# A change to a kernel

A Trainium2 kernel in Tile. Each change is traced through the code before it is run; then its result is given, and at the end why.

## The inputs

From the reference program:

~~~python
D_MODEL = 1024
BATCH = 1
SEQ = 512
DEPTH = 1
EPS = 1e-6
A_HEAD_DIM = 64
A_HEADS_PER_GROUP = 4
A_GROUPS = ((128, 1), (512, 4), (2048, 16))
A_HEADS = A_HEADS_PER_GROUP * len(A_GROUPS)
A_WIDTH = A_HEADS * A_HEAD_DIM
A_OUT = A_HEADS_PER_GROUP * A_HEAD_DIM
A_ROT_DIM = A_HEAD_DIM // 4
A_ROPE_THETA = 500000.0
B_HEADS = 8
B_NOPE = 64
B_ROPE = 32
B_QK = B_NOPE + B_ROPE
B_V = 64
B_Q_RANK = 512
B_KV_RANK = 256
B_ROPE_THETA = 10000.0
B_BLOCK = 128
B_OUT = B_HEADS * B_V
D_FF = 4 * D_MODEL
IN_A = 3 * A_WIDTH
IN_B = B_Q_RANK + B_KV_RANK + B_ROPE
IN_G = 2 * D_MODEL
IN_TOTAL = IN_A + IN_B + IN_G
CHUNK = 64
Q_BLOCK = 128
NEG_BIG = -1e30
EXP_CLIP = 60.0
D_MIX = D_MODEL
N_MIXERS = 4
GROUP_W = D_MIX // N_MIXERS
S5_CH = 16
S5_GROUPS = GROUP_W // S5_CH
S5_STATE = 64
S5_DT_MIN = 1e-3
S5_DT_MAX = 1e-1
HG_HEADS = 4
HG_DH = GROUP_W // HG_HEADS
FOX_HEADS = 4
FOX_DH = GROUP_W // FOX_HEADS
ML_HEADS = 4
ML_DH = GROUP_W // ML_HEADS
ML_CONV = 4
F32 = jnp.float32
def setup_inputs(seed=0):
    out = dict(first_inputs(seed))
    for name, value in second_inputs(seed + 1).items():
        if name != "x":
            out[name + "_2"] = value
    return out
def setup_inputs(seed=0):
    import zlib
    import numpy as np
    out = dict(_drawn_inputs(seed))
    spreads = {}
    factors = {'b_gate': 7.981,
     's5_lambda_re_2': 64.0,
     's5_c_re_2': 2.726,
     'mix_gain_2': 5.301,
     'ln_mix_pre_2': 3.481,
     'ln_mix_post_2': 4.694,
     'ln_ffn_pre_2': 4.369,
     'ln_ffn_post_2': 22.994,
     's5_b_re_2': 2.791,
     's5_b_im_2': 2.947,
     's5_c_im_2': 5.696}
    for name, (base, spread) in spreads.items():
        noise = np.random.default_rng([zlib.crc32(name.encode()), seed]).standard_normal(out[name].shape)
        drawn = base * np.exp(spread * noise) if base else spread * noise
        out[name] = jnp.asarray(drawn.astype(out[name].dtype))
    for name, factor in factors.items():
        out[name] = (out[name] * factor).astype(out[name].dtype)
    return out
~~~

## The kernel

This version passes the check below. Parts that the changes do not touch are left out, as marked.

~~~python
import math
from contextlib import ExitStack, contextmanager
import numpy as np
import concourse.bass as bass
import concourse.tile as tile
from concourse import mybir
from concourse._compat import with_exitstack
F32 = mybir.dt.float32
F32R = mybir.dt.float32r
BF16 = mybir.dt.bfloat16
U32 = mybir.dt.uint32
I32 = mybir.dt.int32
# ... lines 13 to 24 left out
def _units():
# ... lines 26 to 29 left out
    for g in range(3):
        for nm in ("q", "k", "v"):
# ... lines 32 to 34 left out
            for h, (k0, n) in enumerate(TMK[len(c)]):
                u[f"A{nm}{g}", h] = ("w_in", rows(k0, n), c)
# ... lines 37 to 101 left out
    c, s = np.cos(ang).astype(f), np.sin(ang).astype(f)
    return np.concatenate([c, c, -s, s], axis=1)
def _consts():
    c = {}
    c["ident"] = np.eye(128, dtype=np.float32)
    c["ones"] = np.ones((128, 128), np.float32)
    t = np.arange(128)
    c["tri"] = (t[:, None] <= t[None, :]).astype(np.float32)
    c["ropeA"] = np.concatenate(
        [_rope(_perm(g)[128 * j:128 * j + 128], 500000.0, 16) for g in range(2) for j in range(4)], 1)
    c["ropeB"] = np.concatenate([_rope(np.arange(128 * j, 128 * j + 128), 10000.0, 32) for j in range(4)], 1)
    c["ropeS"] = np.concatenate([_rope(_shift_tok(b), 10000.0, 32) for b in range(5)], 1)
    q = np.arange(128)[:, None]
    kk = np.arange(256)[None, :]
    k1 = kk[:, 0:128]
    ok = [abs(kk - q) <= 64, abs(kk - 64 - q) <= 64, abs(k1 - q) <= 64, (k1 - q) % 4 == 0, k1 <= q]
    ms = [np.where(o, 0.0, NEG) for o in ok]
    c["mask"] = np.concatenate(ms, 1).astype(np.float32)
    return c
CONSTS = _consts()
COFF = {}
_n = 0
for _k, _v in CONSTS.items():
    COFF[_k] = (_n, _v.shape[1])
    _n += _v.shape[1]
NCST = _n
P2 = {"lre": 8, "lim": 8, "ldt": 8, "bre": 128, "bim": 128, "cre": 128, "cim": 128, "d": 8, "gb": 12,
      "conv": 16, "wglu": 512}
P2OFF = {}
_n = 0
for _k, _c in P2.items():
    P2OFF[_k] = (_n, _c)
    _n += _c
NP2 = _n
def _hmasks():
    s = np.arange(128)[:, None] % 64
    t = np.arange(64)[None, :]
    m = [s == t]
    for L in (1, 2, 4, 8, 16, 32):
        m.append((s // (2 * L) == t // (2 * L)) & ((s // L) % 2 == 0) & ((t // L) % 2 == 1))
    return np.concatenate(m, 1).astype(np.uint32)
def pack(inp):
    inp = {k: np.asarray(v) for k, v in inp.items()}
    inp = {k: (v[0] if k.endswith("_2") else v) for k, v in inp.items()}
    wp = np.empty(WTOTAL, np.float32)
    for k, (w, r, c) in UNITS.items():
        a = inp[w]
        o = UOFF[k]
        n = 128 * len(r) * len(c)
        c0 = c[0]
        cs = slice(c0, c0 + len(c)) if c == list(range(c0, c0 + len(c))) else c
        blk = np.stack([a[i:i + 128][:, cs] for i in r], 1)
        wp[o:o + n] = blk.reshape(-1)
    pv = np.zeros((128, NPV), np.float32)
    for k, (o, n) in PV.items():
        pv[:, o:o + n] = inp[k].reshape(n, 128).T
    xT = np.ascontiguousarray(inp["x"].reshape(T, KD, 128).transpose(2, 1, 0))
    cst = np.concatenate([CONSTS[k] for k in COFF], 1)
    p2 = np.zeros((128, NP2), np.float32)
    def put(k, a):
        o, n = P2OFF[k]
        p2[0:a.shape[0], o:o + n] = a.reshape(a.shape[0], n)
    def gn(a):
        return a.reshape((8, 2) + a.shape[1:]).transpose((1, 2, 0) + tuple(range(3, a.ndim + 1))).reshape(
            (128, 8) + a.shape[2:])
    put("lre", gn(inp["s5_lambda_re_2"]))
    put("lim", gn(inp["s5_lambda_im_2"]))
    put("ldt", gn(np.broadcast_to(inp["s5_log_dt_2"][:, None], (16, 64))))
    put("bre", gn(inp["s5_b_re_2"]))
    put("bim", gn(inp["s5_b_im_2"]))
    put("cre", gn(inp["s5_c_re_2"].transpose(0, 2, 1)))
    put("cim", gn(inp["s5_c_im_2"].transpose(0, 2, 1)))
    put("d", np.ascontiguousarray(inp["s5_d_2"].reshape(8, 32).T))
    put("gb", np.broadcast_to(inp["gate_bias_2"][None, :], (128, 12)))
    put("conv", inp["mlstm_conv_w_2"].reshape(4, 4, 128).transpose(2, 1, 0))
    put("wglu", inp["s5_w_glu_2"].reshape(2, 128, 256).transpose(1, 0, 2))
    return {"xT": xT, "wp": wp, "pv": pv, "cst": np.ascontiguousarray(cst), "p2": p2, "hm": _hmasks()}
@with_exitstack
def program(ctx: ExitStack, tc: tile.TileContext, A, out):
    nc = tc.nc
# ... lines 182 to 188 stand in the diff
    gpool = ctx.enter_context(tc.tile_pool(name="glob", bufs=1))
    psum = ctx.enter_context(tc.tile_pool(name="ps", bufs=1, space=bass.MemoryType.PSUM))
    dram = ctx.enter_context(tc.tile_pool(name="scr", bufs=1, space=bass.MemoryType.DRAM))
    class CTX:
        pass
    @contextmanager
    def phase(name, **bufs):
        with ExitStack() as st:
            CTX.bufs = bufs
            for a, n in (("cp", "c"), ("sp", "s"), ("up", "u")):
                setattr(CTX, a, st.enter_context(tc.tile_pool(name=f"{n}_{name}", bufs=1, reuse_waits="tile")))
            yield
    def u(nm="u", dt=F32, tag="u"):
        if tag in GLOBAL:
            return gpool.tile([128, 512], dt, name=nm, tag=tag, bufs=GLOBAL[tag])
        return CTX.up.tile([128, 512], dt, name=nm, tag=tag, bufs=CTX.bufs[tag])
    def acc():
        return psum.tile([128, 512], F32, name="acc", tag="acc", bufs=4)
    def mps():
        return psum.tile([128, 512], F32, name="mps", tag="mps", bufs=2)
    def ops():
        return psum.tile([128, 512], F32, name="ops", tag="ops", bufs=2)
    def small(n, nm="s", bufs=8, p=128):
        return CTX.sp.tile([p, n], F32, name=nm, tag=f"s{nm}", bufs=bufs)
    pv = cp.tile([128, NPV], F32, name="pv")
    nc.scalar.dma_start(out=pv, in_=A["pv"])
    nr, nm_ = COFF["ropeA"][0], COFF["mask"][0]
    cst = cp.tile([128, nr], F32, name="cstt")
    def cv(k):
        o, n = COFF[k]
        return cst[:, o:o + n]
    ident, ones, tri = (cv(n) for n in ("ident", "ones", "tri"))
    identb = cp.tile([128, 128], BF16, name="identb")
    def pvc(k, i=0, n=1):
        o, _ = PV[k]
        return pv[:, o + i:o + i + n]
    def wload(keys, pieces=1, between=None, eng=DVE):
        tiles = []
        for key in keys:
            _, r, c = UNITS[key]
            n = len(r) * len(c)
            new = lambda nm, dt, bufs: wpool.tile([128, 1024], dt, name=nm, tag=nm, bufs=bufs)[:, 0:n]
            tiles.append((new("wraw", F32, WB[0]), new("whi", F32R, WB[1]), new("wlo", F32R, WB[1]),
                          UOFF[key], n, len(r)))
        for p in range(pieces):
            cut = lambda n: slice(p * n // pieces, (p + 1) * n // pieces)
            for raw, hi, lo, o, n, nk in tiles:
                nc.sync.dma_start(out=raw[:, cut(n)],
                                  in_=A["wp"][o:o + 128 * n].rearrange("(p n) -> p n", p=128)[:, cut(n)])
            if between is not None:
                between(p)
            for raw, hi, lo, o, n, nk in tiles:
                s = cut(n)
                ACT.copy(hi[:, s], raw[:, s])
                eng.tensor_tensor(lo[:, s], raw[:, s], hi.bitcast(F32)[:, s], op=OP.subtract)
        v = lambda t, nk: t.rearrange("p (k n) -> p k n", k=nk)
        return [(v(hi, nk), v(lo, nk)) for raw, hi, lo, o, n, nk in tiles]
    def wunit(*key):
        return wload([key[0] if len(key) == 1 else key])[0]
    def ktiles(units, col=0, n=128):
        return [(hi[:, k, col:col + n], lo[:, k, col:col + n]) for hi, lo in units for k in range(hi.shape[1])]
    def wtile(keys, eng=DVE):
        return ktiles([wload([key], eng=eng)[0] for key in keys])
    def wrows(nm, n, eng=DVE):
        return ktiles([wload([(nm, h)], eng=eng)[0] for h in range(len(TMK[n]))], 0, n)
    def mm3(ps, w, x, first, last):
        PE.matmul(ps, lhsT=w[0], rhs=x[0], start=first, stop=False)
        PE.matmul(ps, lhsT=w[0], rhs=x[1], start=False, stop=False)
        PE.matmul(ps, lhsT=w[1], rhs=x[0], start=False, stop=last)
    def split(src, scale=None, tag="u", nm="sp"):
        hi, lo = u(nm + "h", F32R, tag=tag), u(nm + "l", F32R, tag=tag)
        if scale is None:
            ACT.copy(hi, src)
            DVE.tensor_tensor(lo, src, hi.bitcast(F32), op=OP.subtract)
        else:
            ACT.activation(hi, src, AF.Copy, scale=scale)
            DVE.scalar_tensor_tensor(lo, src, scale, hi.bitcast(F32), op0=OP.mult, op1=OP.subtract)
        return hi, lo
    def last_pe():
        return next(i for i in reversed(nc.cur_bb.bb.instructions) if i.engine == mybir.EngineType.PE)
    ALL = slice(0, T)
    HALF = (slice(0, 256), slice(256, 512))
    def lin(ps, w, xs, ts=ALL, ks=None):
        n = len(xs)
        for k in ks or range(n):
            mm3(ps, w[k], (xs[k][0][:, ts], xs[k][1][:, ts]), k == 0, k == n - 1)
    def lin_fm(xs, keys, eng=DVE):
        ps = acc()
        lin(ps, wtile(keys, eng), xs)
        return ps
    @contextmanager
    def in_order(engine):
        ins = nc.cur_bb.bb.instructions
        mark = ins[-1]
        yield
        start = next(k for k in reversed(range(len(ins))) if ins[k] is mark) + 1
        prev = None
        for i in [i for i in ins[start:] if i.engine == engine]:
            if prev is not None:
                tc.add_manual_dep(i, prev.name, mybir.DependencyInfo(
                    mybir.DependencyClass.NoSync, mybir.DependencyReason.DATA), reason="in order")
            prev = i
    def woven(steps, hooks):
        with in_order(mybir.EngineType.PE):
            for i, st in enumerate(steps):
                st()
                if i + 1 in hooks:
                    hooks[i + 1]()
            for i in sorted(hooks):
                if i > len(steps):
                    hooks[i]()
    def layer(ms, keys, xs, sink, first=0, carry=None, last=0, post=None, nxt=None, ahead=(), late=None):
        n = len(xs)
        head, body, tail = ms[:first], ms[first:len(ms) - last], ms[len(ms) - last:]
        mm = lambda ps, w, k, ts: lambda: mm3(ps, w[k], (xs[k][0][:, ts], xs[k][1][:, ts]), k == 0, k == n - 1)
        if head:
            before, pre = carry
            A, B = head[:len(head) // 2], head[len(head) // 2:]
            half = lambda i: (ops if i in spare else acc)()[:, 0:256]
            spare = (4, 5, 10, 11)
            with in_order(mybir.EngineType.PE):
                ps, ws = {}, {}
                def run(ms, h, fresh, steps, hooks):
                    for m in ms:
                        if fresh:
                            ws[m] = wtile(keys(m), POOL)
                        ps[m, h] = half(len(ps))
                    for i, (k, m) in enumerate(steps):
# ... lines 317 to 328 stand in the diff
                    run(B, 0, True, by_m(B), {})
                else:
                    run(B[:1], 0, True, by_m(B[:1]), {})
                    before.apply(HALF[1], pre, pre.sums(HALF[0]), WEAVE[1])
                    run(B[1:], 0, True, by_m(B[1:]), {10: lambda: pre.spread(HALF[0])})
                sinks(head if pre.R else B, 0)
                run(B, 1, False, by_k(B), {})
                if not pre.R:
                    sinks(B, 1)
                run(A, 1, True, by_m(A), {3: lambda: each(pre.sums(HALF[1])), 13: lambda: pre.spread(HALF[1])}
                    if pre.R else {})
                sinks(head if pre.R else A, 1)
        if late is not None:
            late()
        for i, m in enumerate(body):
            if i < len(ahead):
                ps, w = ahead[i]
                lin(ps, w, xs, ks=range(n - 2, n))
            else:
                ps = lin_fm(xs, keys(m))
            sink(m, ps, ALL)
        if tail:
            ws = {m: wtile(keys(m)) for m in tail}
            pss = {m: acc() for m in tail}
            for m in tail:
# ... lines 354 to 360 stand in the diff
    class Fill:
        def __init__(self, lag=1):
            self.plan, self.later = [], [None] * lag
        def __call__(self, n=1):
            for _ in range(n):
                f = None
                while self.plan:
                    f = next(self.plan[0], 0)
                    if f != 0:
                        break
                    f = None
                    self.plan.pop(0)
                self.later.append(f)
                f = self.later.pop(0)
                if f is not None:
                    f()
    def lin_tm(ps, xs, pick, w, c0, n):
        K = len(xs)
        for k in range(K):
            wh, wl = w[k]
            xh, xl = pick(xs[k][0]), pick(xs[k][1])
            mm3(ps, (xh, xl), (wh[:, c0:c0 + n], wl[:, c0:c0 + n]), k == 0, k == K - 1)
    class SumSq:
        def __init__(self):
            self.t, self.seen, self.extra = None, set(), {}
        def add(self, src, ts=ALL, eng=None, keep=False):
            if self.t is None:
                self.t = gpool.tile([128, 512], F32, name="ss", tag="ss", bufs=3)
            n = (ts.start, ts.stop)
            if n == (0, T):
                if not self.seen:
                    self.seen = {(h.start, h.stop) for h in HALF}
                    ACT.activation(self.t, src, AF.Square)
                else:
                    for h in HALF:
                        self.add(src[:, h], h, eng)
            elif n not in self.seen:
                self.seen.add(n)
                ACT.activation(self.t[:, ts], src, AF.Square)
            else:
                s = gpool.tile([128, 256], F32, name="sq", tag="sq", bufs=4)
                ACT.activation(s, src, AF.Square)
                if keep:
                    self.extra.setdefault(ts.start, []).append(s)
                else:
                    (eng or DVE).tensor_tensor(self.t[:, ts], self.t[:, ts], s, op=OP.add)
        def sums(self, picks=None, ts=ALL):
            ps = mps()
            if picks is None:
                parts = []
                for h in HALF:
                    if ts.start <= h.start < ts.stop:
                        for t in (0, 128):
                            parts.append([self.t[:, h.start + t:h.start + t + 128]] +
                                         [e[:, t:t + 128] for e in self.extra.get(h.start, ())])
            else:
                parts = [[p(self.t)] for p in picks]
            for i, p in enumerate(parts):
                for n, a in enumerate(p):
                    PE.matmul(ps[0:a.shape[1], i:i + 1], lhsT=a, rhs=ones[:, 0:1], start=(n == 0),
                              stop=(n == len(p) - 1))
            return ps[:, 0:len(parts)]
    def each(steps):
        for _ in steps:
            pass
    def rsq(dst, src, n, pre=None):
        each(rsq_steps(dst, src, n, pre))
    def rsq_steps(dst, src, n, pre=None):
        m, c = dst.shape
        w = cp.tile([128, 64], F32, name="rsq", tag="rsq", bufs=3)
        x, y, t, d = (w[0:m, 16 * i:16 * i + c] for i in range(4))
        if pre is None:
            DVE.tensor_scalar(x, src, 1.0 / n, EPS, op0=OP.mult, op1=OP.add)
        else:
            for i in range(c):
                DVE.tensor_scalar(x[:, i:i + 1], src[:, i:i + 1], pre[1][:, i:i + 1], EPS, op0=OP.mult, op1=OP.add)
        yield
        DVE.tensor_scalar(d.bitcast(I32), x.bitcast(I32), -0.5, 1597463007.0, op0=OP.mult, op1=OP.add)
        DVE.tensor_scalar(y, x, -0.5, None, op0=OP.mult)
        yield
        for last in (False, False, True):
            if c > 4:
                DVE.tensor_tensor(t, d, d, op=OP.mult)
                yield
                DVE.tensor_tensor(t, t, y, op=OP.mult)
            else:
                for i in range(c):
                    e = slice(i, i + 1)
                    DVE.scalar_tensor_tensor(t[:, e], d[:, e], y[:, e], d[:, e], op0=OP.mult, op1=OP.mult)
            if last and pre is not None:
                DVE.tensor_tensor(d, d, pre[0], op=OP.mult)
            yield
            DVE.scalar_tensor_tensor(dst if last else d, t, 1.5, d, op0=OP.add, op1=OP.mult)
            yield
    def spread(r, n=4):
        ps = mps()
        for i in range(n):
            PE.matmul(ps[:, 128 * i:128 * i + 128], lhsT=r[:, i:i + 1].to_broadcast([128, 128]), rhs=ident,
                      start=True, stop=True)
        return ps
    class Post:
        def __init__(self, gk, old, new, pre=None):
            self.gk, self.old, self.new, self.pre, self.ss = gk, old, new, pre, SumSq()
            self.ys = [u("y", tag="h") for _ in range(8)]
        def sink(self, m, ps, ts, part=None):
            y = self.ys[m][:, ts]
            if part is None:
                ACT.copy(y, ps)
            else:
                DVE.tensor_tensor(y, ps, part, op=OP.add)
            self.ss.add(ps if part is None else y, ts, POOL, keep=(m == 7))
        def sums(self, ts):
            j0, n = ts.start // 128, (ts.stop - ts.start) // 128
            self.r = r = cp.tile([128, 4], F32, name="rpost", tag="rpost", bufs=4)[:, 0:n]
            sums = self.ss.sums(ts=ts)
            if self.pre is None:
                yield from rsq_steps(r, sums, D)
            else:
                p = self.pre[:, j0:j0 + n]
                q = cp.tile([128, 4], F32, name="rpost2", tag="rpost2", bufs=2)[:, 0:n]
                DVE.scalar_tensor_tensor(q, p, 1.0 / D, p, op0=OP.mult, op1=OP.mult)
                yield from rsq_steps(r, sums, D, (p, q))
        def spread(self, ts):
            self.R = spread(self.r, 2)[:, 0:256]
        def apply(self, ts, nxt, steps=(), at=0):
            ys = [y[:, ts] for y in self.ys]
            hs = []
            for m in (0, 4):
                h = gpool.tile([128, 4, 256], F32, name="hr", tag="hr", bufs=2)
                nc.sync.dma_start(out=h, in_=self.old[:, m:m + 4, ts])
                hs += [h[:, i] for i in range(4)]
            todo = []
            for m in range(10):
                if m < 8:
                    todo.append(lambda m=m: DVE.tensor_tensor(ys[m], ys[m], self.R, op=OP.mult))
                if 1 <= m < 9:
                    todo.append(lambda m=m: self.add(m - 1, ts, ys[m - 1], hs[m - 1], nxt))
                if m >= 2 and nxt is not None:
                    todo.append(lambda m=m: nxt.low(self.ys[m - 2], m - 2, ts))
            steps = iter(steps)
            with in_order(mybir.EngineType.DVE):
                for i, f in enumerate(todo):
                    f()
                    if i >= at:
                        next(steps, None)
                each(steps)
            if nxt is not None and ts.start:
                for m in range(8):
                    nc.sync.dma_start(out=self.new[:, m, :], in_=self.ys[m])
        def add(self, m, ts, y, h, nxt):
            DVE.scalar_tensor_tensor(y, y, pvc(self.gk, m), h, op0=OP.mult, op1=OP.add)
            if nxt is not None:
                nxt.high(self.ys[m], m, ts)
            else:
                nc.sync.dma_start(out=self.new[:, m, ts], in_=y)
    class Pre:
        def __init__(self, gk):
            self.gk, self.ss = gk, SumSq()
            self.xs = [(u("xh", F32R, tag="xs"), u("xl", F32R, tag="xs")) for _ in range(KD)]
            self.r = cp.tile([128, 4], F32, name=f"r_{gk}")
# ... lines 521 to 527 stand in the diff
                                     op0=OP.mult, op1=OP.subtract)
        def rows(self):
            self.R = u("R")
        def sums(self, ts):
            yield from rsq_steps(self.r[:, ts.start // 128:ts.stop // 128], self.ss.sums(ts=ts), D)
        def spread(self, ts):
            ACT.copy(self.R[:, ts], spread(self.r[:, ts.start // 128:ts.stop // 128], 2)[:, 0:256])
    def rope(X, tab, rot, eng):
        m, h = X.shape[0:2]
        half = rot // 2
        t = small(256, "rope", 2)[0:m]
        t1 = t[:, 0:h * rot].rearrange("p (h r) -> p h r", h=h)
        t2 = t[:, h * rot:2 * h * rot].rearrange("p (h r) -> p h r", h=h)
        b = lambda a: a[:, None, :].to_broadcast([m, h, a.shape[1]])
        eng.tensor_tensor(t1, X, b(tab[:, 0:rot]), op=OP.mult)
        eng.tensor_tensor(t2[:, :, 0:half], X[:, :, half:rot], b(tab[:, rot:rot + half]), op=OP.mult)
        eng.tensor_tensor(t2[:, :, half:rot], X[:, :, 0:half], b(tab[:, rot + half:2 * rot]), op=OP.mult)
        eng.tensor_tensor(X, t1, t2, op=OP.add)
    def tokpick(g, j):
        if g == 0:
            return lambda a: a[:, 128 * j:128 * j + 128]
        return lambda a: a[:, j:T:4]
    def mix1(new):
        H = [u("H", tag="h") for _ in range(KD)]
        ropes = CTX.cp.tile([128, nm_ - nr], F32, name="ropes")
        maskb = CTX.cp.tile([128, 768], BF16, name="maskb")
        def rp(k, i, n):
            o = COFF[k][0] - nr + i * n
            return ropes[:, o:o + n]
        xs = []
        ssx = SumSq()
        def inputs(p):
            for k in (2 * p, 2 * p + 1):
                nc.sync.dma_start(out=H[k], in_=A["xT"][:, k, :])
                xs.append(split(H[k], pvc("norm_mix_pre", k), tag="xs", nm="x"))
        NZ = 3
        ws = [ktiles([w]) for w in wload([("Bz", m) for m in range(NZ)], 4, inputs)]
        nc.sync.dma_start(out=cst, in_=A["cst"][:, 0:nr])
        nc.sync.dma_start(out=ropes, in_=A["cst"][:, nr:nm_])
        nc.gpsimd.dma_start(out=maskb, in_=A["cst"][:, nm_:nm_ + 768])
        POOL.tensor_copy(identb, ident)
        zp = [acc() for _ in range(NZ)]
        for k in range(KD):
            for m in range(NZ):
                mm3(zp[m], ws[m][k], xs[k], k == 0, k == KD - 1)
        zs, ssz = [], [SumSq(), SumSq()]
        def zsink(m, ps):
            sc = pvc("mla_q_norm", m) if m < 4 else pvc("mla_kv_norm", m - 4)
            zs.append(split(ps, sc, nm="z", tag="z"))
            ssz[m // 4].add(ps)
        for k in range(KD):
            ssx.add(H[k])
        for m in range(NZ):
            zsink(m, zp[m])
        for m in range(NZ, 6):
            zsink(m, lin_fm(xs, [("Bz", m)]))
        def shpick(b):
            lo, hi = max(128 * b - 64, 0), min(128 * b + 64, T)
            return lambda a: a[:, lo:hi]
        picks = [tokpick(g, j) for g in range(2) for j in range(4)] + [shpick(b) for b in range(5)]
        rps = ssx.sums(picks)
        r_tm = CTX.cp.tile([128, 13], F32, name="r_tm")
        rsq(r_tm[:, 0:8], rps[:, 0:8], D)
        rsq(r_tm[0:64, 8:13:4], rps[0:64, 8:13:4], D)
        rsq(r_tm[:, 9:12], rps[:, 9:12], D)
        RX = u("RX")
        ACT.copy(RX, spread(r_tm))
        zps = mps()
        for c in range(2):
            for j in range(4):
                PE.matmul(zps[:, 4 * c + j:4 * c + j + 1], lhsT=ssz[c].t[:, 128 * j:128 * j + 128],
                          rhs=ones[:, 0:1], start=True, stop=True)
        rho = CTX.cp.tile([128, 8], F32, name="rho")
        r2 = small(4, "r2", 1)
        DVE.tensor_tensor(r2, r_tm[:, 0:4], r_tm[:, 0:4], op=OP.mult)
        for c in range(2):
            q = rho[:, 4 * c:4 * c + 4]
            DVE.tensor_tensor(q, zps[:, 4 * c:4 * c + 4], r2, op=OP.mult)
            rsq(q, q, (512, 256)[c])
            DVE.tensor_tensor(q, q, r_tm[:, 0:4], op=OP.mult)
# ... lines 608 to 610 left out
        for m in range(8):
# ... lines 612 to 621 left out
            POOL.tensor_tensor(ta, ta, tb, op=OP.add)
            mix.append(split(ta, 0.5, tag="g", nm="mx"))
        po = Post("norm_mix_post", A["xT"], new)
        pre = Pre("norm_mlp_pre")
        layer(list(range(8)), lambda m: [("out", m)], mix, po.sink, last=TAIL, post=po, nxt=pre)
        return po, pre
    def mixers1(xs, zs, r_tm, rho, RX, rp, maskb, shpick):
# ... lines 629 to 632 left out
        def proj_v(g):
# ... lines 634 to 636 left out
            for j in range(5 if g == 0 else 4):
# ... lines 638 to 647 left out
                if g == 0:
                    kp = small(32, "kp", 3)
                    ACT.activation(kp[0:m], ps[0:m, 256:288], AF.Copy, scale=r_tm[0:m, rc:rc + 1])
                    rope(kp[0:m, None, :], rp("ropeS", j, 64)[0:m], 32, POOL)
# ... lines 652 to 656 left out
        def proj_qk(g, nm):
            us = wrows(f"A{nm}{g}", 256)
            res = QKV[g][nm] = [u(f"{nm}T", tag="g"), u(f"{nm}T", tag="g")]
            tps = {}
            for j in range(4):
# ... lines 662 to 667 left out
                rope(t.rearrange("p (h d) -> p h d", h=4)[:, :, 0:16], rp("ropeA", 4 * (g > 0) + j, 32), 16, POOL)
# ... lines 669 to 689 left out
        def rows_b():
            DVE.tensor_scalar(rq, rho[:, 0:4], sB, None, op0=OP.mult)
            ACT.copy(RK, spread(rho[:, 4:8]))
# ... lines 693 to 809 left out
        def weights_a():
# ... lines 811 to 830 left out
            for (g, jp), o in OG.items():
                x = 4 * (g > 0) + 2 * jp
                ov = o.rearrange("p (j h d) -> p j h d", j=2, h=4)
                POOL.tensor_tensor(ov, ov, w[:, x:x + 2, g, :, None].to_broadcast([128, 2, 4, 64]), op=OP.mult)
# ... lines 835 to 948 left out
    def groups(sizes, tiles, xs, sink, carry, down, hid, post, nxt, between=()):
        n0 = 0
        lead = 0
        part = add_part(post)
        for g, n in enumerate(sizes):
# ... lines 954 to 961 left out
            layer(list(range(8)), lambda m: [down(m, g)], [hid[m] for m in ms],
                  lambda m, ps, ts: part(g, last, m, ps, ts), last=TAIL if last else 0, post=post, nxt=nxt)
# ... lines 964 to 974 left out
    def ffn1(carry, old, new, between):
# ... lines 976 to 978 left out
        def sink(key, ps, ts):
# ... lines 980 to 986 left out
            POOL.tensor_tensor(a, a, a, op=OP.mult)
            DVE.tensor_tensor(lo, a, hi.bitcast(F32), op=OP.subtract)
        def stats():
            DVE.tensor_scalar(r2, pre.ss.sums(), 1.0 / D, EPS, op0=OP.mult, op1=OP.add)
# ... lines 991 to 997 left out
    def cmul(re, im, ar, ai, br, bi, t, eng=POOL):
# ... lines 999 to 1004 left out
    class S5:
        def scalars(self):
            n5 = P2OFF["gb"][0]
            self.p2 = p2 = CTX.cp.tile([128, n5], F32, name="p2")
            nc.scalar.dma_start(out=p2, in_=A["p2"][:, 0:n5])
# ... lines 1010 to 1074 left out
        def maps(self, hb):
# ... lines 1076 to 1080 left out
            for t in VP + CP + [C0]:
                POOL.memset(t, 0.0)
            def pad(dst, i, src, neg=False):
                d = dst.rearrange("p (b i e q) -> p b i e q", b=4, i=4, e=2)
                for e in range(2):
                    r = slice(64 * e, 64 * e + 64)
                    POOL.tensor_scalar(d[r, :, i, e, :], src[r], -1.0 if neg else 1.0, 0.0, op0=OP.mult, op1=OP.add)
# ... lines 1088 to 1130 left out
            POOL.memset(self.TM[hb], 0.0)
# ... lines 1132 to 1135 left out
        def tables(self):
            f = lambda t: t.rearrange("p (b c) -> p b c", b=4)
            cur = self.ph[1]
            for hb in range(2):
                self.RH[hb] = u("rh", tag="g")
                for c in range(2):
                    self.CT[c][hb] = u("ct", tag="g")
                    POOL.memset(f(self.CT[c][hb])[:, :, 0:1], 1.0 - c)
                DVE.tensor_copy(f(self.RH[hb]), self.rho4[:, 4 * hb:4 * hb + 4, None].to_broadcast([128, 4, 128]))
                POOL.memset(f(self.RH[hb])[:, :, 0:1], 0.0)
# ... lines 1146 to 1157 left out
    def mix2(carry, old, new, s5):
        o2, ow = P2OFF["gb"][0], P2OFF["wglu"][0]
        p2, wglu = CTX.cp.tile([128, ow - o2], F32, name="p2b"), u("wglu")
        nc.gpsimd.dma_start(out=p2, in_=A["p2"][:, o2:ow])
        nc.gpsimd.dma_start(out=wglu, in_=A["p2"][:, ow:ow + 512])
        causal = CTX.cp.tile([128, 128], BF16, name="causal")
        nc.gpsimd.dma_start(out=causal, in_=A["cst"][:, nm_ + 768:nm_ + 896])
        hm = u("hm", U32)[:, 0:448]
        nc.gpsimd.dma_start(out=hm, in_=A["hm"])
        one256 = CTX.cp.tile([128, 256], F32, name="one256")
        POOL.memset(one256, 1.0)
# ... lines 1169 to 1186 left out
        layer(list(range(8)), lambda m: [("out2", m)], Y, po.sink, ahead=ahead, late=lambda: NC.end(1),
              last=TAIL, post=po, nxt=nxt)
        return po, nxt
    def mixers2(xs, rt, rh, RX, first, s5, p2, pc, wglu, causal, hm, one256):
# ... lines 1191 to 1226 left out
        def s5_in(hb):
# ... lines 1228 to 1240 left out
            POOL.tensor_tensor(t[0], t[0], t[1], op=OP.add)
            POOL.tensor_tensor(t[2], t[2], t[3], op=OP.subtract)
# ... lines 1243 to 1249 left out
            for x in X:
                POOL.memset(f4(x)[:, :, 0:1], 0.0)
            POOL.tensor_tensor(f4(X[0])[:, :, 1:128], f4(t[0])[:, :, 0:127], f4(t[2])[:, :, 0:127], op=OP.subtract)
            POOL.tensor_tensor(f4(X[1])[:, :, 1:128], f4(t[1])[:, :, 0:127], f4(t[3])[:, :, 0:127], op=OP.add)
# ... lines 1254 to 1279 left out
        def s5_norm():
            r = small(4, "r5", 1)
            rsq(r, ssa.sums(), 4 * 256)
            return r
        def s5_end(r):
            RA = spread(r)
# ... lines 1286 to 1305 left out
        def decay(m):
# ... lines 1307 to 1314 left out
            POOL.tensor_tensor(w, w, l1, op=OP.subtract)
# ... lines 1316 to 1327 left out
        def coarse(m):
            b64[m] = hscan(m, 64)
            for L in (256, 128, 64):
# ... lines 1331 to 1337 left out
                POOL.tensor_tensor(e4[:, :, 0], b4[:, :, 0], end[:, :, None].to_broadcast([128, n, L]),
# ... lines 1339 to 1358 left out
        def gates_1():
# ... lines 1360 to 1365 left out
            POOL.memset(FC, 0.0)
# ... lines 1367 to 1414 left out
        def mv_sink(j, ps):
            POOL.memset(MV[j][:, :, 64:65], 1.0)
# ... lines 1417 to 1426 left out
        def fox_sink(nm):
            r1, r2, sg, sc = {"fq": (64, 96, 1.0, 0.125), "fk": (96, 64, -1.0, 1.0)}[nm]
            def sink(m, ps):
                for e in range(2):
# ... lines 1431 to 1433 left out
                    POOL.memset(t[64:97], 0.0)
                    DVE.scalar_tensor_tensor(t[0:64], ps[rr], sc, RX[rr], op0=OP.mult, op1=OP.mult)
                    ACT.activation(t[r1:r1 + 1], Frow[32 * h:32 * h + 1], AF.Copy, scale=sg)
                    POOL.memset(t[r2:r2 + 1], 1.0)
# ... lines 1438 to 1520 left out
        def level(L):
            o_ = []
            for m in range(2):
# ... lines 1524 to 1528 left out
                POOL.tensor_tensor(v3(E), v3(b64[m]), ref, op=OP.subtract)
# ... lines 1530 to 1536 left out
        class Headnorm:
# ... lines 1538 to 1555 left out
            def end(self, i):
# ... lines 1557 to 1561 left out
                for a in range(2):
                    g = pvc("mix_gain_2", self.gi + a)
                    hi, lo = (x[:, HALF[i]] for x in self.res[a])
# ... lines 1565 to 1573 left out
        def d_scores(h, ncm, blocks, ST):
            m, e = h // 2, h % 2
            rr = slice(64 * e, 64 * e + 64)
            for i in blocks:
# ... lines 1578 to 1587 left out
                POOL.affine_select(out=E[:, 0:128], in_=E[:, 0:128], pattern=[[1, 128]], compare_op=OP.is_ge,
# ... lines 1589 to 1636 left out
        plan.extend([tm("hi", hi_sink, 268, POOL), tm("mv", mv_sink, 256, POOL), tm("fv", fv_sink, 256, POOL)])
# ... lines 1638 to 1712 left out
        POOL.memset(half, 0.5)
# ... lines 1714 to 1775 left out
    def ffn2(carry, old, new):
# ... lines 1777 to 1798 left out
        po.spread(HALF[1])
        po.apply(HALF[1], None)
# ... lines 1801 to 1823 left out
~~~

## The check

Each version is built for the chip and then run in the instruction-level simulator with its race detector on. The run must end, and the outputs must be finite and agree with the reference within bounds. A version can fail by a data race, a semaphore race, a deadlock, NaN or inf, wrong values, a read of memory that it has not written, or a refusal by the build. The simulator fills memory that was never written with NaN and refuses most reads of bytes that still belong to an earlier tile. Tile gives a tile its slot at its first write; tiles of one tag take their slots in the order in which the code first writes them, while other ready work may be reordered; a deadlock over slots is found when the kernel is built.

## Change 1, to the kernel above

~~~diff
--- before.py
+++ after.py
@@ -182,7 +182,7 @@
     PE, ACT, DVE, POOL = nc.tensor, nc.scalar, nc.vector, nc.gpsimd
     GLOBAL = {"xs": 16, "h": 8, "g": 18}
     WB = (3, 5)
-    WEAVE = (6, 8)
+    WEAVE = (12, 3)
     HEAD, TAIL = 6, 3
     cp = ctx.enter_context(tc.tile_pool(name="cst", bufs=1))
     wpool = ctx.enter_context(tc.tile_pool(name="w", bufs=1))
@@ -317,12 +317,15 @@
                         mm(ps[m, h], ws[m], k, HALF[h])()
                         if i + 1 in hooks:
                             hooks[i + 1]()
+                    for i in sorted(hooks):
+                        if i > len(steps):
+                            hooks[i]()
                 def sinks(ms, h):
                     for m in ms:
                         sink(m, ps[m, h], HALF[h])
                 by_k = lambda ms: [(k, m) for k in range(n) for m in ms]
                 by_m = lambda ms: [(k, m) for m in ms for k in range(n)]
-                run(A, 0, True, by_k(A), {20: lambda: before.spread(HALF[1])})
+                run(A, 0, True, by_k(A), {22: lambda: before.spread(HALF[1])})
                 if not pre.R:
                     before.apply(HALF[1], pre)
                     sinks(A, 0)
@@ -354,7 +357,7 @@
                 lin(pss[m][:, HALF[0]], ws[m], xs, HALF[0])
                 sink(m, pss[m][:, HALF[0]], HALF[0])
             woven([mm(pss[m][:, HALF[1]], ws[m], k, HALF[1]) for m in tail for k in range(n)],
-                  {3: lambda: each(post.sums(HALF[0])), 13: lambda: post.spread(HALF[0])})
+                  {6: lambda: each(post.sums(HALF[0])), 15: lambda: post.spread(HALF[0])})
             for m in tail:
                 sink(m, pss[m][:, HALF[1]], HALF[1])
             post.apply(HALF[0], nxt, post.sums(HALF[1]), WEAVE[0])
@@ -521,7 +524,7 @@
             self.R = None
         def high(self, h, k, ts):
             ACT.activation(self.xs[k][0][:, ts], h[:, ts], AF.Copy, scale=pvc(self.gk, k))
-            self.ss.add(h[:, ts], ts, POOL, keep=(k >= 6))
+            self.ss.add(h[:, ts], ts, POOL, keep=(k >= 7))
         def low(self, h, k, ts):
             hi, lo = self.xs[k]
             DVE.scalar_tensor_tensor(lo[:, ts], h[:, ts], pvc(self.gk, k), hi.bitcast(F32)[:, ts],
~~~

### Trace

1. Hunks in order.
 - `WEAVE = (6, 8)` becomes `(12, 3)`: the todo index where rsq steps start between DVE operations in `Post.apply`. It touches tags `mps`, `sq`, `rsq`, `rpost`, among others.
 - `run` gains a loop firing hooks with `i > len(steps)`; the first A run spreads at 22, not 20.
 - The tail `woven` hooks move from 3/13 to 6/15.
 - `Pre.high` keeps only k = 7 in `extra`, so the k = 6 square goes through a POOL add into `self.t`. Tag `sq`, bufs=4.

2. Does every hook fire exactly once? `Pre.xs` has KD = 8 entries and HEAD = 6 suggests three m per half. `by_k(A)` then has 24 steps, so 22 fires inside the loop. `run(B[1:], ...)` has 16 steps with its hook at 10; `run(A, 1, ...)` has at least 24 with hooks at 3 and 13. The in-loop test reaches `i + 1 == len(steps)`, and the new loop takes only `i > len(steps)`, so the two are disjoint. `woven` already holds the same leftover loop, so tail hooks 6 and 15 fire for any step count, in order.

3. Is `r` ready for the spread at 22? `before.spread(HALF[1])` reads `self.r`, rebound by `post.sums(HALF[1])` at its first `next`. That generator goes into `post.apply(HALF[0], nxt, ..., WEAVE[0])`. With `nxt`, todo holds 8 multiplies, 8 adds and 8 lows, 24 entries. From i = 12 to 23 there are 12 `next` calls. With c = 2, `rsq_steps` yields 1 + 1 + 3·2 = 8 times, so 9 calls finish it. With `nxt` None todo has 16 entries and 4 calls; `each(steps)` drains the rest. All of `r` is written, in the code, before any spread.

4. Does the later start strand an `sq` slot? The Post keeps its m = 7 square of HALF[1] until the sums matmuls. Todo order is mul0; mul1, add0; mul2, add1, low0; mul3, add2, low1; mul4, add3, low2; mul5 at 12, add4 at 13. `nxt.high` for k = 0 writes `t` directly (`elif n not in self.seen`), so k = 1, 2, 3 take three `sq` tiles before 12. Kept plus three is four, exactly `bufs=4`. The fourth new tile, at 13, follows the sums matmuls emitted by the first `next` at 12. Even strict rotation onto the kept slot therefore waits only for earlier code. The fit is exact, without a cycle.

5. Does starting at 3 read incomplete sums? `before.apply(HALF[1], pre, pre.sums(HALF[0]), WEAVE[1])` sums `t[:, 0:256]` and `extra[0]`. All eight HALF[0] `high` calls belong to the preceding apply. The first HALF[1] `high` is add0 at i = 2 and writes `t[:, 256:512]`, disjoint columns. The kept HALF[0] tile is released by the sums at 3, before k = 1 takes its `sq` at 4.

6. Can the DVE chain and PE chain now wait on each other? DVE at 3 waits for the PE sums, which by `in_order(PE)` follow the B[:1] matmuls. Those need HALF[0] of `xs`, finished by the previous apply, and weights whose low parts POOL makes. POOL's HALF[0] square adds depend on ACT and earlier DVE work. The multiplies at 0 to 2 need `self.R`, whose spread at step 22 precedes B. Nothing waits on a DVE entry after 3, so the earlier point costs only stall time.

7. `mps` has two slots. In apply HALF[0], R takes one and sums(HALF[1]) the other; the spread at 22 needs one released by DVE reads already emitted. In apply HALF[1], R and sums(HALF[0]) hold both; `pre.spread(HALF[0])` at hook 10 follows the whole apply, so both readers precede it. In the tail, sums at 6 and spread at 15 keep their order, and HALF[0] sinks precede `woven`. The matmuls between write `acc`, another tag.

8. Keep at 7: each `parts` entry now has two operands; `start=(n == 0)` and `stop=(n == len(p) - 1)` follow the length. Each column's group closes before the next `start`, so the clearing of the bank's bits, which the Trainium skill's PSUM page describes, costs nothing. The k = 6 square is added by `POOL.tensor_tensor` over SBUF operands only, legal for that engine, and goes through tracked tiles before the sums. Fewer `sq` slots stay held. The sum has the same eight terms.

9. Some calls in the left-out lines of `groups` and `ffn1` cannot be traced; `pre.ss.sums()` there works with either count of extras. The riskiest access is `sq` around i = 13 in apply HALF[0], closed by the sums matmuls at 12. No fault was found; a pass is forecast.

Verdict before the run: it passes the check (chance of passing: 90 in 100).

### Result

The version passed the check.

## Why change 1 passed

A near version read memory that it had not written, or went out of bounds:

~~~text
RuntimeError: Attempt to read data for sbuf tensor R_8056 (id: 1074) accessed memory that's potentially conflicting with
  - hidl_7534 (line 204, id: 994)
  - hidh_7571 (line 204, id: 999)
~~~

From that version to this one:

~~~diff
--- before.py
+++ after.py
@@ -304,7 +304,7 @@
         if head:
             before, pre = carry
-            A, B = head[:4], head[4:]
+            A, B = head[:len(head) // 2], head[len(head) // 2:]
             half = lambda i: (ops if i in spare else acc)()[:, 0:256]
-            spare = (4, 5, 9, 10)
+            spare = (4, 5, 10, 11)
             with in_order(mybir.EngineType.PE):
                 ps, ws = {}, {}
@@ -318,4 +318,7 @@
                         if i + 1 in hooks:
                             hooks[i + 1]()
+                    for i in sorted(hooks):
+                        if i > len(steps):
+                            hooks[i]()
                 def sinks(ms, h):
                     for m in ms:
@@ -522,5 +525,5 @@
         def high(self, h, k, ts):
             ACT.activation(self.xs[k][0][:, ts], h[:, ts], AF.Copy, scale=pvc(self.gk, k))
-            self.ss.add(h[:, ts], ts, POOL, keep=(k >= 6))
+            self.ss.add(h[:, ts], ts, POOL, keep=(k >= 7))
         def low(self, h, k, ts):
             hi, lo = self.xs[k]
~~~

The easiest break is a hook numbered past the end of its step list. In `run`, `if i + 1 in hooks` fires only while steps remain. `run(B[1:], 0, True, by_m(B[1:]), {10: lambda: pre.spread(HALF[0])})` is what writes `self.R[:, ts]` for HALF[0], and the sinks that follow use that row.

Taking the head as HEAD = 6 and n = KD = 8 (the call is left out), this version has three m per half. `B[1:]` then has 16 steps and hook 10 fires inside the loop. `head[:4]` in the near version leaves two m in B, so `B[1:]` has 8 steps. Without the added `for i in sorted(hooks)` loop, hook 10 is dropped and the first half of R is never written. The message fits: a read of `R_8056` meets bytes that still belong to `hidl_7534` and `hidh_7571`. It names the tiles, not the missing spread; that link comes from the code.

The even split alone fires the hook; the leftover loop covers a shorter list. The kernel before change 1 already had the even split, which protected it without the loop. Each repair alone against the near version: not run.

The deciding rule, that most reads of bytes that still belong to an earlier tile are refused, is the check's.

On a chip. No chip run of this version is shown, and a pass in the simulator leaves that open.

The trace in hindsight. The forecast was right. Step 2 decided it: it counted 24 steps for `by_k(A)` and 16 for `B[1:]`, so every hook fires once; the count rests on a left-out call for the head length.

Recounted and holding: 24 todo entries, 8 yields, 12 calls from entry 12, and four `sq` tiles before entry 13.

Two slips in step 6. "The multiplies at 0 to 2": entries 0 and 1 are multiplies, entry 2 is `add0`. "Nothing waits on a DVE entry after 3": `nxt.high` for m = 1 reads what entry 4 writes.

Step 9 called `sq` the riskiest access; the near run failed at R instead, through a split that change 1 does not have. The pass settles the doubt over left-out calls in step 9 for the simulator.

To carry over. When a change alters how a list of steps is split, compare each hook's number with the new list length and check whether a hook past the end still fires, above all one that writes a tile read next.
